# A change to a kernel

A Trainium2 kernel in raw Bass. Each change is traced through the code before it is run; then its result is given, and at the end why.

## The inputs

From the reference program:

~~~python
D_MODEL = 2048
BATCH = 1
SEQ = 256
DEPTH = 2
D_MIX = D_MODEL
ATT_GROUPS = ((128, 1), (512, 4), (2048, 16))
N_ATT_GROUPS = len(ATT_GROUPS)
ATT_WIDTH = D_MIX // 4
ATT_HEAD_DIM = 64
ATT_HEADS = ATT_WIDTH // ATT_HEAD_DIM
ATT_QKV = N_ATT_GROUPS * ATT_WIDTH
ROT_DIM = ATT_HEAD_DIM // 4
ROPE_THETA = 500000.0
ATT_BLOCK = 128
SGU_WIDTH = D_MIX // 4
SGU_GROUPS = 4
SGU_GROUP_DIM = SGU_WIDTH // SGU_GROUPS
SGU_CHUNK = 128
MLSTM_WIDTH = D_MIX - ATT_WIDTH - SGU_WIDTH
MLSTM_HEADS = 4
MLSTM_HEAD_DIM = MLSTM_WIDTH // MLSTM_HEADS
MLSTM_CHUNK = 128
CONV_WIDTH = 4
LN_EPS = 1e-5
SPLIT_SIZES = (
    ATT_QKV, ATT_QKV, ATT_QKV, ATT_WIDTH,
    SGU_WIDTH, SGU_WIDTH, SGU_WIDTH,
    MLSTM_WIDTH, MLSTM_WIDTH, MLSTM_WIDTH,
    MLSTM_WIDTH, MLSTM_WIDTH,
    MLSTM_HEADS, MLSTM_HEADS,
)
D_IN = sum(SPLIT_SIZES)
kernel_name = 'hybrid_dilated_attn_sgu_mlstm_deepnorm'
F32 = jnp.float32
_drawn_inputs = setup_inputs
def setup_inputs(seed: int = 0) -> dict:
    key = jax.random.key(seed)
    ks = jax.random.split(key, 16)
    beta = (8.0 * DEPTH) ** -0.25
    x = jax.random.normal(ks[0], (BATCH, SEQ, D_MODEL), F32)
    positions = jnp.broadcast_to(jnp.arange(SEQ, dtype=jnp.int32)[None, :], (BATCH, SEQ))
    w_in = jax.random.normal(ks[1], (DEPTH, D_MODEL, D_IN), F32) * D_MODEL ** -0.5
    sgu_ln_g = 1.0 + 0.1 * jax.random.normal(ks[2], (DEPTH, SGU_WIDTH), F32)
    sgu_ln_b = 0.1 * jax.random.normal(ks[3], (DEPTH, SGU_WIDTH), F32)
    w_spatial = jax.random.normal(ks[4], (DEPTH, SGU_GROUPS, SGU_CHUNK, SGU_CHUNK), F32) * SGU_CHUNK ** -0.5
    b_spatial = 1.0 + 0.1 * jax.random.normal(ks[5], (DEPTH, SGU_GROUPS, SGU_CHUNK), F32)
    conv_w = jax.random.normal(ks[6], (DEPTH, CONV_WIDTH, 2 * MLSTM_WIDTH), F32) * CONV_WIDTH ** -0.5
    conv_b = 0.01 * jax.random.normal(ks[7], (DEPTH, 2 * MLSTM_WIDTH), F32)
    b_igate = 0.1 * jax.random.normal(ks[8], (DEPTH, MLSTM_HEADS), F32)
    b_fgate = jnp.linspace(3.0, 6.0, MLSTM_HEADS, dtype=F32)[None, :] + 0.1 * jax.random.normal(ks[9], (DEPTH, MLSTM_HEADS), F32)
    head_norm_g = 1.0 + 0.1 * jax.random.normal(ks[10], (DEPTH, MLSTM_WIDTH), F32)
    w_out = jax.random.normal(ks[11], (DEPTH, D_MIX, D_MODEL), F32) * (D_MIX ** -0.5) * beta
    ln_g = 1.0 + 0.1 * jax.random.normal(ks[12], (DEPTH, D_MODEL), F32)
    ln_b = 0.1 * jax.random.normal(ks[13], (DEPTH, D_MODEL), F32)
    return {'x': x, 'positions': positions, 'w_in': w_in, 'sgu_ln_g': sgu_ln_g, 'sgu_ln_b': sgu_ln_b,
            'w_spatial': w_spatial, 'b_spatial': b_spatial, 'conv_w': conv_w, 'conv_b': conv_b,
            'b_igate': b_igate, 'b_fgate': b_fgate, 'head_norm_g': head_norm_g, 'w_out': w_out,
            'ln_g': ln_g, 'ln_b': ln_b}
def setup_inputs(seed=0):
    import zlib
    import numpy as np
    out = dict(_drawn_inputs(seed))
    spreads = {}
    factors = {'sgu_ln_g': 7.908,
     'sgu_ln_b': 8.0,
     'b_spatial': 5.623,
     'conv_b': 8.0,
     'b_igate': 64.0,
     'head_norm_g': 2.72}
    for name, (base, spread) in spreads.items():
        noise = np.random.default_rng([zlib.crc32(name.encode()), seed]).standard_normal(out[name].shape)
        drawn = base * np.exp(spread * noise) if base else spread * noise
        out[name] = __import__('jax').numpy.asarray(drawn.astype(out[name].dtype))
    for name, factor in factors.items():
        out[name] = (out[name] * factor).astype(out[name].dtype)
    return out
~~~

## The kernel

This version passes the check below. Parts that the changes do not touch are left out, as marked.

~~~python
from contextlib import ExitStack
import concourse.bass as bass
from concourse import mybir
F32, F32R, I32 = mybir.dt.float32, mybir.dt.float32r, mybir.dt.int32
ALU, ACT, AX = mybir.AluOpType, mybir.ActivationFunctionType, mybir.AxisListType
P = 128
DEPTH, SEQ, D = 2, 256, 2048
TT = SEQ // P
KT = D // P
BW = 512
KC = 2
CH = KT // KC
RING = 4
GROUPS, HEADS, HD = 3, 8, 64
DILATION = (1, 4, 16)
WINDOW = (128, 512, 2048)
PAIRS = HEADS // 2
ROT = 8
ROPE_THETA = 500000.0
MH, MD = 4, 256
SG, SGD = 4, 128
NG = 2 * MH
EPS = 1e-5
ALPHA = (2.0 * DEPTH) ** 0.25
SCALE = HD ** -0.5
MSCALE = MD ** -0.5
NEG = -3.0e38
N_PARAMS = 9
AQ, AK, AV, AG, SU, SV, SGATE, MQ, MK, MV, MO, MG = 0, 3, 6, 9, 10, 11, 12, 13, 15, 17, 19, 21
GATES = 23 * BW
N_LOOP = 1
N_SU, N_SV, N_CONV, N_MV, N_MG1, N_SG, N_OUT = 13, 14, 15, 19, 21, 22, 23
NBLK = 27
Q_GATES, Q_SU, Q_SV, Q_CONV, Q_MV, Q_MG1, Q_SG, Q_OUT = 13, 14, 15, 16, 20, 22, 23, 24
QBLK = 28
OUT_ORDER = (0, 1, 4, 5, 6, 7, 2, 3)
XP = D // BW
X_DVE, X_POOL = (3, 4, 5, 5), (0, 0, 1, 3)
class Own:
    def __init__(self, eng, sem):
        self.eng, self.sem, self.n = eng, sem, 0
    def __call__(self, ins):
        self.n += 1
        ins.then_inc(self.sem, 1)
        self.eng.wait_ge(self.sem, self.n)
def hybrid_layers(nc, x, positions, w_in, w_out, gate_bias, sgu_g, sgu_b, w_spatial, b_spatial,
                  conv_w, conv_b, head_g, ln_g, ln_b, out):
    with ExitStack() as ctx:
        def sb(name, shape, dt=F32):
            return ctx.enter_context(nc.sbuf_tensor(name, shape, dt))
        def sem(name):
            return ctx.enter_context(nc.semaphore(name))
# ... lines 53 to 55 left out
        xT_hi = sb("xT_hi", [P, KT, SEQ], F32R)
        xT_lo = sb("xT_lo", [P, KT, SEQ], F32R)
        xres = sb("xres", [P, TT, D])
        mix = sb("mix", [P, TT, D])
# ... lines 60 to 85 left out
        pos_i = sb("pos_i", [P, TT], I32)
# ... lines 87 to 116 left out
        gw_hi, gw_lo = (gw[:, 0:KT * 2 * NG].rearrange("p (k i g) -> p k i g", k=KT, i=2)[:, :, i, :]
                        for i in range(2))
        fold = sb("fold", [2 * NG, NG])
        gprod = z[0:2 * NG, 0, 0, 0:SEQ]
        gtmp = z[0:MH, 0, 1, 0:SEQ]
        grow = arena[0:MH, 7680:8192].rearrange("p (a t) -> p a t", a=2)
        gcum, ga, gmax, gm = (conv_y[0:MH, i // 2, i % 2, :] for i in range(4))
# ... lines 124 to 130 left out
        ps = [ctx.enter_context(nc.psum_tensor(f"ps{i}", [P, BW], F32)) for i in range(8)]
        w_landed = [sem(f"w_landed{i}") for i in range(RING)]
        w_hi_done, w_lo_done = sem("w_hi_done"), sem("w_lo_done")
        w_used = sem("w_used")
        tile1_ps = sem("tile1_ps")
        gates_ps = sem("gates_ps")
        z_act, z_dve = sem("z_act"), sem("z_dve")
        xt_ps, xt_hi, xt_lo = sem("xt_ps"), sem("xt_hi"), sem("xt_lo")
        x_landed = [sem(f"x_landed{i}") for i in range(XP)]
        pos_landed = sem("pos_landed")
        gw_landed, params, lngb_landed = sem("gw_landed"), sem("params"), sem("lngb_landed")
        gw_hi_done, gw_lo_done = sem("gw_hi_done"), sem("gw_lo_done")
        consts, tables = sem("consts"), sem("tables")
        own_dve, own_pool, own_act = sem("own_dve"), sem("own_pool"), sem("own_act")
# ... lines 145 to 161 left out
        mden_ps, mden_done, mnum_ps, h_done = sem("mden_ps"), sem("mden_done"), sem("mnum_ps"), sem("h_done")
        h_root, h_norm = sem("h_root"), sem("h_norm")
        mix_att, mix_ml = sem("mix_att"), sem("mix_ml")
        ln_stats, ln_root, ln_rstd, ln_norm = sem("ln_stats"), sem("ln_root"), sem("ln_rstd"), sem("ln_norm")
        x_dve, x_pool = sem("x_dve"), sem("x_pool")
        stored = sem("stored")
        def used(l, n, c):
            return (l * NBLK + n) * CH + c + 1 + RING
        def taken_act(l, q):
            return l * Q_OUT + q + 2
        def taken_dve(l, q):
            return l * QBLK + q + 3
        spots = iter(range(128))
        def carry_dve():
            at = next(spots)
            return nc.vector.tensor_copy(carried[0:1, at:at + 1], eps[0:1, 0:1])
        def carry_pool():
            at = next(spots)
            nc.gpsimd.tensor_tensor(carried[0:1, at:at + 1], sel[0:1, 0, 0:1], sel[0:1, 0, 0:1], ALU.mult)
        last_out = D // BW - 1
        block = ctx.enter_context(nc.Block())
        @block.sync
        def _(sp):
            sp.dma_start(pos_i[:], positions[0].rearrange("(t p) -> p t", p=P),
                         allow_slow_non_contiguous=True).then_inc(pos_landed, 16)
            for l in range(DEPTH):
                def load(w, n, col, order):
                    for c in range(CH):
                        sp.wait_ge(w_lo_done, (l * NBLK + n) * CH + (c + 1))
                        rows = order[c] * KC * P
                        sp.dma_start(w_raw[:, c % RING],
                                     w[l, rows:rows + KC * P, col:col + BW]
                                     .rearrange("(k p) n -> p k n", p=P)
                                     ).then_inc(w_landed[c % RING], 16)
                plain = tuple(range(CH))
                load(w_in, 0, AG * BW, plain)
                sp.wait_ge(gw_lo_done, l + 1)
                sp.dma_start(gw_raw[:], w_in[l, :, GATES:GATES + NG]
                             .rearrange("(k p) n -> p k n", p=P)).then_inc(gw_landed, 16)
                for g in range(GROUPS):
                    for j, col in enumerate((AQ, AK, AV, MO)):
                        load(w_in, N_LOOP + g * 4 + j, g * BW + col * BW, plain)
                for n, col in ((N_SU, SU), (N_SV, SV), (N_CONV, MQ), (N_CONV + 1, MQ + 1),
                               (N_CONV + 2, MK), (N_CONV + 3, MK + 1), (N_MV, MV), (N_MV + 1, MV + 1),
                               (N_MG1, MG + 1), (N_SG, SGATE)):
                    load(w_in, n, col * BW, plain)
                for i in range(D // BW):
                    load(w_out, N_OUT + i, i * BW, OUT_ORDER)
            for t, i, ready, n in ((1, 0, x_dve, 1), (1, 1, x_dve, 2), (0, 0, x_dve, 3), (1, 2, x_pool, 1),
                                   (0, 1, x_dve, 4), (1, 3, x_pool, 2), (0, 2, x_dve, 5), (0, 3, x_pool, 3)):
                sp.wait_ge(ready, DEPTH * (X_DVE if ready is x_dve else X_POOL)[-1] + n)
                c = slice(i * BW, (i + 1) * BW)
                sp.dma_start(out[0, t * P:(t + 1) * P, c], xres[:, t, c]).then_inc(stored, 16)
            sp.wait_ge(stored, TT * XP * 16)
        @block.tensor
        def _(pe):
            pe.sem_inc(w_used, RING)
            pe.wait_ge(consts, 1)
            for l in range(DEPTH):
                def chunks(n, q, s, c0, c1, order=tuple(range(CH)), tiles=tuple(range(TT))):
                    if c0 == 0:
                        pe.wait_ge(z_dve, taken_dve(l, q - 2))
                        if 2 <= q < Q_OUT + 2:
                            pe.wait_ge(z_act, taken_act(l, q - 2))
                    for c in range(c0, c1):
                        pe.wait_ge(w_lo_done, (l * NBLK + n) * CH + c + 1 + RING)
                        for k in range(KC):
                            for t in tiles:
                                for i, (a, b) in enumerate(((xT_hi, w_hi), (xT_hi, w_lo), (xT_lo, w_hi))):
                                    mm = pe.matmul(ps[2 * s + t][:], a[:, order[c] * KC + k, t * P:(t + 1) * P],
                                                   b[:, c % RING, k], start=(c + k + i == 0),
                                                   stop=(c == CH - 1 and k == KC - 1 and i == 2))
                        mm.then_inc(tile1_ps if tiles == (1,) else w_used, 1)
                def transposes(src, first, order, u, ready=()):
                    for sm, value in ready:
                        pe.wait_ge(sm, value)
                    if u >= 4:
                        pe.wait_ge(xt_lo, l * 2 * CH + first + u - 3)
                    for k in range(KC):
                        for t in range(TT):
                            at = order[u] * KC + k
                            tr = pe.transpose(ps[4 + u % 4][:, (k * TT + t) * P:(k * TT + t + 1) * P],
                                              src[:, t, at * P:(at + 1) * P], ident[:])
                    tr.then_inc(xt_ps, 1)
                def first_block(n, q, src, first, order, u0, ready):
                    for u in range(u0, 4):
                        transposes(src, first, order, u, ready.get(u, ()))
                    for c in range(CH):
                        pe.wait_ge(xt_lo, l * 2 * CH + first + c + 1)
                        chunks(n, q, 0, c, c + 1, order)
                        if c + 4 < CH:
                            transposes(src, first, order, c + 4, ready.get(c + 4, ()))
                first_block(0, 0, xres, 0, tuple(range(CH)), 0, {
                    2 * i: ((x_dve, l * X_DVE[-1] + X_DVE[i]),) +
                           (((x_pool, l * X_POOL[-1] + X_POOL[i]),) if X_POOL[i] else ())
                    for i in range(XP)})
                for g in range(GROUPS):
                    q0 = g * 4 + 1
                    pair = l * (GROUPS * PAIRS) + g * PAIRS
                    qk = l * (GROUPS * 2) + g * 2
                    def head_transposes(which):
                        pe.wait_ge(roped, qk + which + 1)
                        if which == 1:
                            pe.wait_ge(og_act, pair + 1)
                            pe.wait_ge(og_dve, pair + 1)
                        for m in range(PAIRS):
                            for t in range(TT):
                                at = ((m % 2) * TT + t) * P
                                tr = pe.transpose(ps[4 + 2 * which + m // 2][:, at:at + P],
                                                  z[:, which, t, m * P:(m + 1) * P], ident[:])
                        tr.then_inc(qk_ps, 1)
# ... lines 273 to 285 left out
                    def prob_transposes(p):
                        pe.wait_ge(probs, pair + p + 1)
                        pe.wait_ge(og_act, pair + p + 1)
                        pe.wait_ge(og_dve, pair + p + 1)
                        for h in range(2):
                            for i in range(3):
                                tr = pe.transpose(ps[6 + h][:, i * P:(i + 1) * P],
                                                  pr[:, p % 2, h, i * P:(i + 1) * P], ident[:])
                        tr.then_inc(pT_ps, 1)
# ... lines 295 to 401 left out
                def mlstm_scores(h):
                    if h < 2:
                        pe.wait_ge(conv_silu, (l + 1) * 8)
                        pe.wait_ge(conv_done, (l + 1) * 8)
                    else:
                        pe.wait_ge(msc_done, l * MH + h - 1)
                    for cols, s, t0 in ((slice(0, SEQ), 0, 0), (slice(SEQ, 3 * P), 1, P)):
                        for d in range(2):
                            mm = pe.matmul(ps[4 + h % 2][:, cols], qkT[:, 8 + 2 * h + d, s * P:(s + 1) * P],
                                           qkT[:, 2 * h + d, t0:SEQ], start=(d == 0), stop=(d == 1))
                    mm.then_inc(msc_ps, 1)
# ... lines 413 to 424 left out
                for h in range(MH):
# ... lines 426 to 435 left out
                    mm = pe.matmul(o[:, MD:2 * MD], scE[:, h, 2 * P:3 * P], vM[:, 1, v],
                                   start=False, stop=True)
                    mm.then_inc(mnum_ps, 1)
                chunks(N_MG1, Q_MG1, 0, 5, CH)
                chunks(N_SG, Q_SG, 1, 0, 4)
                transposes(mix, CH, OUT_ORDER, 0, ((mden_done, l + 1), (mix_att, l + 1)))
                transposes(mix, CH, OUT_ORDER, 1)
                chunks(N_SG, Q_SG, 1, 4, CH)
                first_block(N_OUT, Q_OUT, mix, CH, OUT_ORDER, 2, {
                    2: ((h_done, (l + 1) * MH), (mix_ml, l + 1)),
                    6: ((z_dve, taken_dve(l, Q_SG)),)})
                for i in range(1, last_out):
                    chunks(N_OUT + i, Q_OUT + i, i % 2, 0, CH, OUT_ORDER)
                last = (N_OUT + last_out, Q_OUT + last_out, last_out % 2)
                chunks(*last, 0, CH - RING, OUT_ORDER)
                for t in (1, 0):
                    chunks(*last, CH - RING, CH, OUT_ORDER, tiles=(t,))
        @block.scalar
        def _(act):
            own = Own(act, own_act)
            A = nc.scalar.activation
            for i in range(XP):
                c = slice(i * BW, (i + 1) * BW)
                act.dma_start(xres[:, :, c], x[0, :, c].rearrange("(t p) n -> p t n", p=P)
                              ).then_inc(x_landed[i], 16)
            act.wait_ge(tables, 1)
            A(sincos[:], ang[:], ACT.Sin).then_inc(tables, 1)
            act.sem_inc(z_act, 1)
            for l in range(DEPTH):
                def split(n, c0, c1):
                    for c in range(c0, c1):
                        act.wait_ge(w_landed[c % RING], ((l * NBLK + n) * (CH // RING) + c // RING + 1) * 16)
                        act.wait_ge(w_used, used(l, n, c - RING))
                        A(w_hi[:, c % RING], w_raw[:, c % RING], ACT.Copy).then_inc(w_hi_done, 1)
                def operand(n, c0, first, order, u0=0, u1=CH):
                    for u in range(u0, u1):
                        if u >= c0:
                            split(n, u, u + 1)
                        act.wait_ge(xt_ps, l * 2 * CH + first + u + 1)
                        A(xT_hi[:, order[u] * KC:(order[u] + 1) * KC, :],
                          ps[4 + u % 4][:].rearrange("p (k t) -> p k t", k=KC), ACT.Copy).then_inc(xt_hi, 1)
                operand(0, 0, 0, tuple(range(CH)))
                split(N_LOOP, 0, RING)
                act.wait_ge(gw_landed, (l + 1) * 16)
                A(gw_hi[:], gw_raw[:], ACT.Copy).then_inc(gw_hi_done, 1)
# ... lines 481 to 484 left out
                    def take(n, s, dst):
                        act.wait_ge(w_used, used(l, n, -1))
                        A(dst, ps[2 * s][:], ACT.Copy).then_inc(z_act, 1)
                    def transposed(which, dst):
                        act.wait_ge(qk_ps, qk + which + 1)
                        A(dst[:, 0:2, :], ps[4 + 2 * which][:].rearrange("p (m t) -> p m t", m=2),
                          ACT.Copy).then_inc(qkT_act, 1)
                    def exponentials(p):
                        act.wait_ge(masked, pair + p + 1)
                        for h in range(2):
                            for t, cols in ((0, slice(0, P)), (1, slice(P, 3 * P))):
                                e = A(pr[:, p % 2, h, cols], pr[:, p % 2, h, cols], ACT.Exp, scale=SCALE,
                                      bias=nmax[:, t, 2 * p + h:2 * p + h + 1],
                                      accum_out=ssum[:, t, 2 * p + h:2 * p + h + 1])
                        e.then_inc(probs, 1)
                    def prob_copy(p):
                        act.wait_ge(pT_ps, pair + p + 1)
                        A(pT[:, 0, :], ps[6][:, 0:3 * P], ACT.Copy).then_inc(pT_act, 1)
                    def output_copy(p):
                        act.wait_ge(pv_done, pair + p + 1)
                        A(og[:, :, 2 * p * HD:(2 * p + 1) * HD],
                          ps[6][:, 3 * P:4 * P].rearrange("p (t c) -> p t c", t=TT), ACT.Copy).then_inc(og_act, 1)
# ... lines 507 to 541 left out
                def take(n, s, dst):
                    act.wait_ge(w_used, used(l, n, -1))
                    A(dst, ps[2 * s][:], ACT.Copy).then_inc(z_act, 1)
# ... lines 545 to 606 left out
                act.wait_ge(z_dve, taken_dve(l, Q_MG1))
                A(mix[:, 1, 3 * BW:4 * BW], mix[:, 1, 3 * BW:4 * BW], ACT.Silu).then_inc(mg_silu, 1)
                split(N_SG, 4, 8)
                operand(N_OUT, RING, CH, OUT_ORDER, 0, 2)
                split(N_OUT, 0, 4)
                operand(N_OUT, RING, CH, OUT_ORDER, 2, 4)
                act.wait_ge(w_used, used(l, N_OUT, -1))
                A(mix[:, 0, BW:2 * BW], ps[2][:], ACT.Silu)
                A(mix[:, 1, BW:2 * BW], ps[3][:], ACT.Silu).then_inc(z_act, 1)
                operand(N_OUT, RING, CH, OUT_ORDER, 4, CH)
                for i in range(1, D // BW):
                    split(N_OUT + i, 0, 8)
                for i, (t, pieces) in enumerate(((1, (2, 3)), (0, (3,)))):
                    act.wait_ge(ln_stats, l * TT + i + 1)
                    A(rstd[:, 0, t, 0:1], mv[:, t, 0, 1:2], ACT.Sqrt, bias=eps[:]).then_inc(ln_root, 1)
                    c = xres[:, t, pieces[0] * BW:D]
                    own(A(c, c, ACT.Identity, bias=nmean[:, t:t + 1], scale=one[:]))
                    act.wait_ge(ln_rstd, l * TT + i + 1)
                    for p in pieces:
                        c = xres[:, t, p * BW:(p + 1) * BW]
                        A(c, c, ACT.Copy, scale=rstd[:, 1, t, 0:1]).then_inc(ln_norm, 1)
        @block.vector
        def _(dve):
            own = Own(dve, own_dve)
            V = nc.vector
# ... lines 632 to 659 left out
            for g in range(GROUPS):
                own(TS(dist_and, dist[:], DILATION[g] - 1, None, ALU.bitwise_and))
                f = TS(masks[:, g, :], dist_and, 0.0, NEG, ALU.not_equal, ALU.mult)
                own(f) if g < GROUPS - 1 else f.then_inc(tables, 1)
            for l in range(DEPTH):
                def split(n, c0, c1):
                    for c in range(c0, c1):
                        dve.wait_ge(w_hi_done, (l * NBLK + n) * CH + c + 1)
                        TTn(w_lo[:, c % RING], w_raw[:, c % RING], w_hi[:, c % RING].bitcast(F32),
                            ALU.subtract).then_inc(w_lo_done, 1)
                def operand(n, c0, first, order, u0=0, u1=CH):
                    for u in range(u0, u1):
                        if u >= c0:
                            split(n, u, u + 1)
                        dve.wait_ge(xt_hi, l * 2 * CH + first + u + 1)
                        k = slice(order[u] * KC, (order[u] + 1) * KC)
                        TTn(xT_lo[:, k, :], ps[4 + u % 4][:].rearrange("p (k t) -> p k t", k=KC),
                            xT_hi[:, k, :].bitcast(F32), ALU.subtract).then_inc(xt_lo, 1)
                def take(n, s, dst):
                    dve.wait_ge(w_used, used(l, n, -1))
                    V.tensor_copy(dst, ps[2 * s + 1][:]).then_inc(z_dve, 1)
                operand(0, 0, 0, tuple(range(CH)))
                split(N_LOOP, 0, RING)
                dve.wait_ge(gw_hi_done, l + 1)
                TTn(gw_lo[:], gw_raw[:], gw_hi[:].bitcast(F32), ALU.subtract).then_inc(gw_lo_done, 1)
# ... lines 685 to 688 left out
                    def transposed(which, dst):
                        dve.wait_ge(qk_ps, qk + which + 1)
                        V.tensor_copy(dst[:, 2:4, :], ps[5 + 2 * which][:].rearrange("p (m t) -> p m t", m=2)
                                      ).then_inc(qkT_dve, 1)
# ... lines 693 to 708 left out
                    def prob_copy(p):
                        dve.wait_ge(pT_ps, pair + p + 1)
                        V.tensor_copy(pT[:, 1, :], ps[7][:, 0:3 * P]).then_inc(pT_dve, 1)
                    def output_copy(p):
                        dve.wait_ge(pv_done, pair + p + 1)
                        V.tensor_copy(og[:, :, (2 * p + 1) * HD:(2 * p + 2) * HD],
                                      ps[7][:, 3 * P:4 * P].rearrange("p (t c) -> p t c", t=TT)).then_inc(og_dve, 1)
# ... lines 716 to 835 left out
                    def at(t):
                        return store[:, 1 + h // 2, t, (h % 2) * MD:(h % 2 + 1) * MD]
# ... lines 838 to 873 left out
                split(N_SG, 3, 4)
                take(N_SG, 0, mix[:, 1, 3 * BW:4 * BW])
                split(N_SG, 4, 8)
                operand(N_OUT, RING, CH, OUT_ORDER, 0, 2)
                split(N_OUT, 0, 4)
                operand(N_OUT, RING, CH, OUT_ORDER, 2, 4)
                dve.wait_ge(z_act, taken_act(l, Q_SG))
                TTn(mix[:, :, BW:2 * BW], mix[:, :, BW:2 * BW], su[:], ALU.mult).then_inc(z_dve, 1)
                operand(N_OUT, RING, CH, OUT_ORDER, 4, CH)
                def residual(i, t):
                    c = xres[:, t, i * BW:(i + 1) * BW]
                    return STT(c, c, ALPHA, ps[2 * (i % 2) + t][:], ALU.mult, ALU.add)
                def statistics(i, t):
                    return V.bn_stats(stats[:, t, i, :], xres[:, t, i * BW:(i + 1) * BW])
                for i in range(last_out):
                    split(N_OUT + i + 1, 0, 4)
# ... lines 890 to 897 left out
                for i, (t, finished, pieces) in enumerate((
# ... lines 899 to 911 left out
                    def centred(c):
                        return STT(xres[:, t, c], xres[:, t, c], mv[:, t, 0, 0:1], lngb[:, 0, c],
                                   ALU.subtract, ALU.mult)
# ... lines 915 to 918 left out
                    for p in range(pieces):
                        if p == 1:
                            own(centred(slice(BW, pieces * BW)))
                        c = slice(p * BW, (p + 1) * BW)
                        STT(xres[:, t, c], xres[:, t, c], rstd[:, 1, t, 0:1], lngb[:, 1, c],
                            ALU.mult, ALU.add).then_inc(x_dve, 1)
        @block.gpsimd
        def _(pool):
            own = Own(pool, own_pool)
            G = nc.gpsimd
# ... lines 929 to 933 left out
                            pattern=[[-1, MH], [0, P]], channel_multiplier=1)
            G.iota(dist[:, 0:P], pattern=[[-1, P]], base=0, channel_multiplier=1)
            G.iota(dist[:, P:3 * P], pattern=[[-1, 2 * P]], base=P, channel_multiplier=1).then_inc(consts, 1)
            for i in range(XP):
                pool.wait_ge(x_landed[i], 16)
                for ready, count in ((x_dve, X_DVE), (x_pool, X_POOL)):
                    n = count[i] - (count[i - 1] if i else 0)
                    if n:
                        pool.sem_inc(ready, n)
            pool.wait_ge(tables, 3)
            for cols, base in ((slice(0, P), 0), (slice(P, 3 * P), P)):
                n = cols.stop - cols.start
# ... lines 946 to 953 left out
            pool.sem_inc(merged, 1)
            pool.sem_inc(og_act, 1)
            for l in range(DEPTH):
                pool.wait_ge(x_dve, (l + 1) * X_DVE[-1])
                carry_pool()
                def load(dst, src):
                    pool.dma_start(dst, src).then_inc(params, 16)
                def row(w, c0, c1):
                    return w[l, c0:c1].partition_broadcast(P)
# ... lines 963 to 982 left out
                        def halves(t):
                            return z[:, which, t, :].rearrange("p (h c) -> p h c", c=HD)
                        def trig(i, t):
                            return sincos[:, i, t, :].unsqueeze(1).to_broadcast([P, HEADS, ROT])
# ... lines 987 to 1008 left out
                    def heads(v, t):
                        return v[:, t, :].rearrange("p (h c) -> p h c", c=HD)
                    def by_head(f, t):
                        return f[:, t, :].unsqueeze(2).to_broadcast([P, HEADS, HD])
# ... lines 1013 to 1066 left out
def kernel(x, positions, w_in, sgu_ln_g, sgu_ln_b, w_spatial, b_spatial, conv_w, conv_b,
# ... lines 1068 to 1070 left out
    from concourse.bass_utils import run_bass_kernel_spmd
    nc = bacc.Bacc("TRN2", target_bir_lowering=False, num_devices=1)
    arrays = {
        "x": x, "positions": positions, "w_in": w_in, "w_out": w_out,
        "gate_bias": np.stack([b_igate, b_fgate], axis=2),
        "sgu_g": sgu_ln_g, "sgu_b": sgu_ln_b,
        "w_spatial": np.transpose(w_spatial, (0, 2, 1, 3)),
# ... lines 1078 to 1083 left out
    args = [nc.dram_tensor(k, v.shape, mybir.dt.from_np(v.dtype), kind="ExternalInput").ap()
            for k, v in arrays.items()]
    out = nc.dram_tensor("out_dram", (1, SEQ, D), F32, kind="ExternalOutput").ap()
# ... lines 1087 to 1090 left out
~~~

## The check

Each version is built for the chip and then run in the instruction-level simulator with its race detector on. The run must end, and the outputs must be finite and agree with the reference within bounds. A version can fail by a data race, a semaphore race, a deadlock, NaN or inf, wrong values, a read of memory that it has not written, or a refusal by the build. The simulator fills memory that was never written with NaN and refuses most reads of bytes that still belong to an earlier tile.

## Change 1, to the kernel above

~~~diff
--- before.py
+++ after.py
@@ -35,7 +35,10 @@
 QBLK = 28
 OUT_ORDER = (0, 1, 4, 5, 6, 7, 2, 3)
 XP = D // BW
-X_DVE, X_POOL = (3, 4, 5, 5), (0, 0, 1, 3)
+X_DVE, X_POOL = 5, 3
+X1 = (("d", 1), ("d", 2), ("p", 1), ("p", 2))
+X0 = (("d", 3), ("d", 4), ("d", 5), ("p", 3))
+UNITS = tuple((c, 1, 2) for c in range(4)) + tuple((c, 0, 1) for c in range(4)) + tuple((c, 0, 2) for c in range(4, 8))
 class Own:
     def __init__(self, eng, sem):
         self.eng, self.sem, self.n = eng, sem, 0
@@ -43,7 +46,7 @@
         self.n += 1
         ins.then_inc(self.sem, 1)
         self.eng.wait_ge(self.sem, self.n)
-def hybrid_layers(nc, x, positions, w_in, w_out, gate_bias, sgu_g, sgu_b, w_spatial, b_spatial,
+def hybrid_layers(nc, x, x_t, positions, w_in, w_out, gate_bias, sgu_g, sgu_b, w_spatial, b_spatial,
                   conv_w, conv_b, head_g, ln_g, ln_b, out):
     with ExitStack() as ctx:
         def sb(name, shape, dt=F32):
@@ -117,6 +120,7 @@
         gw_hi, gw_lo = (gw[:, 0:KT * 2 * NG].rearrange("p (k i g) -> p k i g", k=KT, i=2)[:, :, i, :]
                         for i in range(2))
         fold = sb("fold", [2 * NG, NG])
+        xt_raw = mix[:].rearrange("p a (b t) -> p (a b) t", t=SEQ)
         gprod = z[0:2 * NG, 0, 0, 0:SEQ]
         gtmp = z[0:MH, 0, 1, 0:SEQ]
         grow = arena[0:MH, 7680:8192].rearrange("p (a t) -> p a t", a=2)
@@ -137,6 +141,7 @@
         z_act, z_dve = sem("z_act"), sem("z_dve")
         xt_ps, xt_hi, xt_lo = sem("xt_ps"), sem("xt_hi"), sem("xt_lo")
         x_landed = [sem(f"x_landed{i}") for i in range(XP)]
+        xt_landed = [sem(f"xt_landed{c}") for c in range(CH)]
         pos_landed = sem("pos_landed")
         gw_landed, params, lngb_landed = sem("gw_landed"), sem("params"), sem("lngb_landed")
         gw_hi_done, gw_lo_done = sem("gw_hi_done"), sem("gw_lo_done")
@@ -178,15 +183,20 @@
         def carry_pool():
             at = next(spots)
             nc.gpsimd.tensor_tensor(carried[0:1, at:at + 1], sel[0:1, 0, 0:1], sel[0:1, 0, 0:1], ALU.mult)
+        def xt_first(l):
+            return 0 if l == 0 else (CH + CH) + (l - 1) * (CH + len(UNITS))
+        def mix_first(l):
+            return CH if l == 0 else xt_first(l) + len(UNITS)
         last_out = D // BW - 1
         block = ctx.enter_context(nc.Block())
         @block.sync
         def _(sp):
-            sp.dma_start(pos_i[:], positions[0].rearrange("(t p) -> p t", p=P),
-                         allow_slow_non_contiguous=True).then_inc(pos_landed, 16)
             for l in range(DEPTH):
                 def load(w, n, col, order):
                     for c in range(CH):
+                        if l == 0 and n == 0:
+                            sp.dma_start(xt_raw[:, c * KC:(c + 1) * KC, :], x_t[:, c * KC:(c + 1) * KC, :]
+                                         ).then_inc(xt_landed[c], 16)
                         sp.wait_ge(w_lo_done, (l * NBLK + n) * CH + (c + 1))
                         rows = order[c] * KC * P
                         sp.dma_start(w_raw[:, c % RING],
@@ -209,7 +219,7 @@
                     load(w_out, N_OUT + i, i * BW, OUT_ORDER)
             for t, i, ready, n in ((1, 0, x_dve, 1), (1, 1, x_dve, 2), (0, 0, x_dve, 3), (1, 2, x_pool, 1),
                                    (0, 1, x_dve, 4), (1, 3, x_pool, 2), (0, 2, x_dve, 5), (0, 3, x_pool, 3)):
-                sp.wait_ge(ready, DEPTH * (X_DVE if ready is x_dve else X_POOL)[-1] + n)
+                sp.wait_ge(ready, (DEPTH - 1) * (X_DVE if ready is x_dve else X_POOL) + n)
                 c = slice(i * BW, (i + 1) * BW)
                 sp.dma_start(out[0, t * P:(t + 1) * P, c], xres[:, t, c]).then_inc(stored, 16)
             sp.wait_ge(stored, TT * XP * 16)
@@ -218,7 +228,7 @@
             pe.sem_inc(w_used, RING)
             pe.wait_ge(consts, 1)
             for l in range(DEPTH):
-                def chunks(n, q, s, c0, c1, order=tuple(range(CH)), tiles=tuple(range(TT))):
+                def chunks(n, q, s, c0, c1, order=tuple(range(CH)), tiles=tuple(range(TT)), done=w_used):
                     if c0 == 0:
                         pe.wait_ge(z_dve, taken_dve(l, q - 2))
                         if 2 <= q < Q_OUT + 2:
@@ -231,30 +241,67 @@
                                     mm = pe.matmul(ps[2 * s + t][:], a[:, order[c] * KC + k, t * P:(t + 1) * P],
                                                    b[:, c % RING, k], start=(c + k + i == 0),
                                                    stop=(c == CH - 1 and k == KC - 1 and i == 2))
-                        mm.then_inc(tile1_ps if tiles == (1,) else w_used, 1)
-                def transposes(src, first, order, u, ready=()):
+                        if done is not None:
+                            mm.then_inc(done, 1)
+                def transposes(src, base, order, u, i, t0=0, t1=TT, ready=()):
                     for sm, value in ready:
                         pe.wait_ge(sm, value)
-                    if u >= 4:
-                        pe.wait_ge(xt_lo, l * 2 * CH + first + u - 3)
+                    if i >= 4:
+                        pe.wait_ge(xt_lo, base + i - 3)
                     for k in range(KC):
-                        for t in range(TT):
+                        for t in range(t0, t1):
                             at = order[u] * KC + k
-                            tr = pe.transpose(ps[4 + u % 4][:, (k * TT + t) * P:(k * TT + t + 1) * P],
+                            to = k * (t1 - t0) + t - t0
+                            tr = pe.transpose(ps[4 + i % 4][:, to * P:(to + 1) * P],
                                               src[:, t, at * P:(at + 1) * P], ident[:])
                     tr.then_inc(xt_ps, 1)
-                def first_block(n, q, src, first, order, u0, ready):
+                def out_block(n, q, src, base, order, u0, ready):
                     for u in range(u0, 4):
-                        transposes(src, first, order, u, ready.get(u, ()))
+                        transposes(src, base, order, u, u, ready=ready.get(u, ()))
                     for c in range(CH):
-                        pe.wait_ge(xt_lo, l * 2 * CH + first + c + 1)
+                        pe.wait_ge(xt_lo, base + c + 1)
                         chunks(n, q, 0, c, c + 1, order)
                         if c + 4 < CH:
-                            transposes(src, first, order, c + 4, ready.get(c + 4, ()))
-                first_block(0, 0, xres, 0, tuple(range(CH)), 0, {
-                    2 * i: ((x_dve, l * X_DVE[-1] + X_DVE[i]),) +
-                           (((x_pool, l * X_POOL[-1] + X_POOL[i]),) if X_POOL[i] else ())
-                    for i in range(XP)})
+                            transposes(src, base, order, c + 4, c + 4, ready=ready.get(c + 4, ()))
+                def unit(i):
+                    u, t0, t1 = UNITS[i]
+                    ready = []
+                    for t in range(t0, t1):
+                        if u % 2 == 0:
+                            kind, n = (X0, X1)[t][u // 2]
+                            ready.append((x_dve, (l - 1) * X_DVE + n) if kind == "d"
+                                         else (x_pool, (l - 1) * X_POOL + n))
+                    transposes(xres, xt_first(l), plain, u, i, t0, t1, ready)
+                plain = tuple(range(CH))
+                if l == 0:
+                    pe.sem_inc(xt_ps, CH)
+                    for c in range(CH):
+                        pe.wait_ge(xt_lo, c + 1)
+                        chunks(0, 0, 0, c, c + 1)
+                else:
+                    def of_tile(c, t):
+                        pe.wait_ge(xt_lo, xt_first(l) + (c + 1 if t else c + 5))
+                        chunks(0, 0, 0, c, c + 1, tiles=(t,), done=w_used if t == 0 else None)
+                    unit(2)
+                    of_tile(0, 1)
+                    unit(3)
+                    of_tile(1, 1)
+                    of_tile(2, 1)
+                    unit(4)
+                    of_tile(3, 1)
+                    unit(5)
+                    of_tile(0, 0)
+                    unit(6)
+                    of_tile(1, 0)
+                    unit(7)
+                    of_tile(2, 0)
+                    unit(8)
+                    of_tile(3, 0)
+                    for c in range(4, CH):
+                        if c + 5 < 12:
+                            unit(c + 5)
+                        pe.wait_ge(xt_lo, xt_first(l) + c + 5)
+                        chunks(0, 0, 0, c, c + 1)
                 for g in range(GROUPS):
                     q0 = g * 4 + 1
                     pair = l * (GROUPS * PAIRS) + g * PAIRS
@@ -438,43 +485,67 @@
                     mm.then_inc(mnum_ps, 1)
                 chunks(N_MG1, Q_MG1, 0, 5, CH)
                 chunks(N_SG, Q_SG, 1, 0, 4)
-                transposes(mix, CH, OUT_ORDER, 0, ((mden_done, l + 1), (mix_att, l + 1)))
-                transposes(mix, CH, OUT_ORDER, 1)
+                transposes(mix, mix_first(l), OUT_ORDER, 0, 0, ready=((mden_done, l + 1), (mix_att, l + 1)))
+                transposes(mix, mix_first(l), OUT_ORDER, 1, 1)
                 chunks(N_SG, Q_SG, 1, 4, CH)
-                first_block(N_OUT, Q_OUT, mix, CH, OUT_ORDER, 2, {
+                out_block(N_OUT, Q_OUT, mix, mix_first(l), OUT_ORDER, 2, {
                     2: ((h_done, (l + 1) * MH), (mix_ml, l + 1)),
                     6: ((z_dve, taken_dve(l, Q_SG)),)})
                 for i in range(1, last_out):
                     chunks(N_OUT + i, Q_OUT + i, i % 2, 0, CH, OUT_ORDER)
                 last = (N_OUT + last_out, Q_OUT + last_out, last_out % 2)
                 chunks(*last, 0, CH - RING, OUT_ORDER)
-                for t in (1, 0):
-                    chunks(*last, CH - RING, CH, OUT_ORDER, tiles=(t,))
+                chunks(*last, CH - RING, CH, OUT_ORDER, tiles=(1,), done=tile1_ps)
+                if l == DEPTH - 1:
+                    chunks(*last, CH - RING, CH, OUT_ORDER, tiles=(0,))
+                else:
+                    chunks(*last, CH - RING, CH - 1, OUT_ORDER, tiles=(0,))
+                    transposes(xres, xt_first(l + 1), plain, 0, 0, 1, 2, ((x_dve, l * X_DVE + X1[0][1]),))
+                    transposes(xres, xt_first(l + 1), plain, 1, 1, 1, 2)
+                    chunks(*last, CH - 1, CH, OUT_ORDER, tiles=(0,))
         @block.scalar
         def _(act):
             own = Own(act, own_act)
             A = nc.scalar.activation
-            for i in range(XP):
-                c = slice(i * BW, (i + 1) * BW)
-                act.dma_start(xres[:, :, c], x[0, :, c].rearrange("(t p) n -> p t n", p=P)
-                              ).then_inc(x_landed[i], 16)
+            act.dma_start(pos_i[:], positions[0].rearrange("(t p) -> p t", p=P),
+                          allow_slow_non_contiguous=True).then_inc(pos_landed, 16)
             act.wait_ge(tables, 1)
             A(sincos[:], ang[:], ACT.Sin).then_inc(tables, 1)
             act.sem_inc(z_act, 1)
             for l in range(DEPTH):
-                def split(n, c0, c1):
+                def split(n, c0, c1, l=l):
                     for c in range(c0, c1):
                         act.wait_ge(w_landed[c % RING], ((l * NBLK + n) * (CH // RING) + c // RING + 1) * 16)
                         act.wait_ge(w_used, used(l, n, c - RING))
                         A(w_hi[:, c % RING], w_raw[:, c % RING], ACT.Copy).then_inc(w_hi_done, 1)
-                def operand(n, c0, first, order, u0=0, u1=CH):
+                def operand(base, order, u, i, t0=0, t1=TT):
+                    act.wait_ge(xt_ps, base + i + 1)
+                    A(xT_hi[:, order[u] * KC:(order[u] + 1) * KC, t0 * P:t1 * P],
+                      ps[4 + i % 4][:, 0:KC * (t1 - t0) * P].rearrange("p (k t) -> p k t", k=KC),
+                      ACT.Copy).then_inc(xt_hi, 1)
+                def unit(i):
+                    operand(xt_first(l), range(CH), UNITS[i][0], i, *UNITS[i][1:])
+                def mix_units(u0, u1):
                     for u in range(u0, u1):
-                        if u >= c0:
-                            split(n, u, u + 1)
-                        act.wait_ge(xt_ps, l * 2 * CH + first + u + 1)
-                        A(xT_hi[:, order[u] * KC:(order[u] + 1) * KC, :],
-                          ps[4 + u % 4][:].rearrange("p (k t) -> p k t", k=KC), ACT.Copy).then_inc(xt_hi, 1)
-                operand(0, 0, 0, tuple(range(CH)))
+                        if u >= RING:
+                            split(N_OUT, u, u + 1)
+                        operand(mix_first(l), OUT_ORDER, u, u)
+                if l == 0:
+                    for c in range(CH):
+                        split(0, c, c + 1)
+                        act.wait_ge(xt_landed[c], 16)
+                        A(xT_hi[:, c * KC:(c + 1) * KC, :], xt_raw[:, c * KC:(c + 1) * KC, :], ACT.Copy
+                          ).then_inc(xt_hi, 1)
+                    for i in range(XP):
+                        c = slice(i * BW, (i + 1) * BW)
+                        act.dma_start(xres[:, :, c], x[0, :, c].rearrange("(t p) n -> p t n", p=P)
+                                      ).then_inc(x_landed[i], 16)
+                else:
+                    for i in range(4, 8):
+                        unit(i)
+                    for c in range(4, CH):
+                        split(0, c, c + 1)
+                        unit(c + 4)
                 split(N_LOOP, 0, RING)
                 act.wait_ge(gw_landed, (l + 1) * 16)
                 A(gw_hi[:], gw_raw[:], ACT.Copy).then_inc(gw_hi_done, 1)
@@ -607,15 +678,17 @@
                 act.wait_ge(z_dve, taken_dve(l, Q_MG1))
                 A(mix[:, 1, 3 * BW:4 * BW], mix[:, 1, 3 * BW:4 * BW], ACT.Silu).then_inc(mg_silu, 1)
                 split(N_SG, 4, 8)
-                operand(N_OUT, RING, CH, OUT_ORDER, 0, 2)
+                mix_units(0, 2)
                 split(N_OUT, 0, 4)
-                operand(N_OUT, RING, CH, OUT_ORDER, 2, 4)
+                mix_units(2, 4)
                 act.wait_ge(w_used, used(l, N_OUT, -1))
                 A(mix[:, 0, BW:2 * BW], ps[2][:], ACT.Silu)
                 A(mix[:, 1, BW:2 * BW], ps[3][:], ACT.Silu).then_inc(z_act, 1)
-                operand(N_OUT, RING, CH, OUT_ORDER, 4, CH)
+                mix_units(4, CH)
                 for i in range(1, D // BW):
                     split(N_OUT + i, 0, 8)
+                def next_unit(i):
+                    operand(xt_first(l + 1), range(CH), UNITS[i][0], i, *UNITS[i][1:])
                 for i, (t, pieces) in enumerate(((1, (2, 3)), (0, (3,)))):
                     act.wait_ge(ln_stats, l * TT + i + 1)
                     A(rstd[:, 0, t, 0:1], mv[:, t, 0, 1:2], ACT.Sqrt, bias=eps[:]).then_inc(ln_root, 1)
@@ -625,6 +698,17 @@
                     for p in pieces:
                         c = xres[:, t, p * BW:(p + 1) * BW]
                         A(c, c, ACT.Copy, scale=rstd[:, 1, t, 0:1]).then_inc(ln_norm, 1)
+                    if l < DEPTH - 1:
+                        if t == 1:
+                            split(0, 0, 1, l + 1)
+                            next_unit(0)
+                            next_unit(1)
+                            split(0, 1, 2, l + 1)
+                            split(0, 2, 3, l + 1)
+                        else:
+                            next_unit(2)
+                            next_unit(3)
+                            split(0, 3, 4, l + 1)
         @block.vector
         def _(dve):
             own = Own(dve, own_dve)
@@ -662,23 +746,40 @@
                 f = TS(masks[:, g, :], dist_and, 0.0, NEG, ALU.not_equal, ALU.mult)
                 own(f) if g < GROUPS - 1 else f.then_inc(tables, 1)
             for l in range(DEPTH):
-                def split(n, c0, c1):
+                def split(n, c0, c1, l=l):
                     for c in range(c0, c1):
                         dve.wait_ge(w_hi_done, (l * NBLK + n) * CH + c + 1)
                         TTn(w_lo[:, c % RING], w_raw[:, c % RING], w_hi[:, c % RING].bitcast(F32),
                             ALU.subtract).then_inc(w_lo_done, 1)
-                def operand(n, c0, first, order, u0=0, u1=CH):
+                def operand(base, order, u, i, t0=0, t1=TT):
+                    dve.wait_ge(xt_hi, base + i + 1)
+                    k = slice(order[u] * KC, (order[u] + 1) * KC)
+                    TTn(xT_lo[:, k, t0 * P:t1 * P],
+                        ps[4 + i % 4][:, 0:KC * (t1 - t0) * P].rearrange("p (k t) -> p k t", k=KC),
+                        xT_hi[:, k, t0 * P:t1 * P].bitcast(F32), ALU.subtract).then_inc(xt_lo, 1)
+                def unit(i):
+                    operand(xt_first(l), range(CH), UNITS[i][0], i, *UNITS[i][1:])
+                def mix_units(u0, u1):
                     for u in range(u0, u1):
-                        if u >= c0:
-                            split(n, u, u + 1)
-                        dve.wait_ge(xt_hi, l * 2 * CH + first + u + 1)
-                        k = slice(order[u] * KC, (order[u] + 1) * KC)
-                        TTn(xT_lo[:, k, :], ps[4 + u % 4][:].rearrange("p (k t) -> p k t", k=KC),
-                            xT_hi[:, k, :].bitcast(F32), ALU.subtract).then_inc(xt_lo, 1)
+                        if u >= RING:
+                            split(N_OUT, u, u + 1)
+                        operand(mix_first(l), OUT_ORDER, u, u)
                 def take(n, s, dst):
                     dve.wait_ge(w_used, used(l, n, -1))
                     V.tensor_copy(dst, ps[2 * s + 1][:]).then_inc(z_dve, 1)
-                operand(0, 0, 0, tuple(range(CH)))
+                if l == 0:
+                    for c in range(CH):
+                        split(0, c, c + 1)
+                        k = slice(c * KC, (c + 1) * KC)
+                        dve.wait_ge(xt_hi, c + 1)
+                        TTn(xT_lo[:, k, :], xt_raw[:, k, :], xT_hi[:, k, :].bitcast(F32), ALU.subtract
+                            ).then_inc(xt_lo, 1)
+                else:
+                    for i in range(4, 8):
+                        unit(i)
+                    for c in range(4, CH):
+                        split(0, c, c + 1)
+                        unit(c + 4)
                 split(N_LOOP, 0, RING)
                 dve.wait_ge(gw_hi_done, l + 1)
                 TTn(gw_lo[:], gw_raw[:], gw_hi[:].bitcast(F32), ALU.subtract).then_inc(gw_lo_done, 1)
@@ -874,15 +975,19 @@
                 split(N_SG, 3, 4)
                 take(N_SG, 0, mix[:, 1, 3 * BW:4 * BW])
                 split(N_SG, 4, 8)
-                operand(N_OUT, RING, CH, OUT_ORDER, 0, 2)
+                mix_units(0, 2)
                 split(N_OUT, 0, 4)
-                operand(N_OUT, RING, CH, OUT_ORDER, 2, 4)
+                mix_units(2, 4)
                 dve.wait_ge(z_act, taken_act(l, Q_SG))
                 TTn(mix[:, :, BW:2 * BW], mix[:, :, BW:2 * BW], su[:], ALU.mult).then_inc(z_dve, 1)
-                operand(N_OUT, RING, CH, OUT_ORDER, 4, CH)
+                mix_units(4, CH)
                 def residual(i, t):
+                    if l == 0 and t == 0:
+                        dve.wait_ge(x_landed[i], 16)
                     c = xres[:, t, i * BW:(i + 1) * BW]
                     return STT(c, c, ALPHA, ps[2 * (i % 2) + t][:], ALU.mult, ALU.add)
+                def next_unit(i):
+                    operand(xt_first(l + 1), range(CH), UNITS[i][0], i, *UNITS[i][1:])
                 def statistics(i, t):
                     return V.bn_stats(stats[:, t, i, :], xres[:, t, i * BW:(i + 1) * BW])
                 for i in range(last_out):
@@ -922,6 +1027,17 @@
                         c = slice(p * BW, (p + 1) * BW)
                         STT(xres[:, t, c], xres[:, t, c], rstd[:, 1, t, 0:1], lngb[:, 1, c],
                             ALU.mult, ALU.add).then_inc(x_dve, 1)
+                        if l < DEPTH - 1 and p == 0:
+                            if t == 1:
+                                split(0, 0, 1, l + 1)
+                                next_unit(0)
+                                next_unit(1)
+                            else:
+                                next_unit(2)
+                                next_unit(3)
+                                split(0, 2, 3, l + 1)
+                    if l < DEPTH - 1:
+                        split(0, 1, 2, l + 1) if t else split(0, 3, 4, l + 1)
         @block.gpsimd
         def _(pool):
             own = Own(pool, own_pool)
@@ -934,12 +1050,6 @@
                             pattern=[[-1, MH], [0, P]], channel_multiplier=1)
             G.iota(dist[:, 0:P], pattern=[[-1, P]], base=0, channel_multiplier=1)
             G.iota(dist[:, P:3 * P], pattern=[[-1, 2 * P]], base=P, channel_multiplier=1).then_inc(consts, 1)
-            for i in range(XP):
-                pool.wait_ge(x_landed[i], 16)
-                for ready, count in ((x_dve, X_DVE), (x_pool, X_POOL)):
-                    n = count[i] - (count[i - 1] if i else 0)
-                    if n:
-                        pool.sem_inc(ready, n)
             pool.wait_ge(tables, 3)
             for cols, base in ((slice(0, P), 0), (slice(P, 3 * P), P)):
                 n = cols.stop - cols.start
@@ -954,7 +1064,8 @@
             pool.sem_inc(merged, 1)
             pool.sem_inc(og_act, 1)
             for l in range(DEPTH):
-                pool.wait_ge(x_dve, (l + 1) * X_DVE[-1])
+                if l:
+                    pool.wait_ge(x_dve, l * X_DVE)
                 carry_pool()
                 def load(dst, src):
                     pool.dma_start(dst, src).then_inc(params, 16)
@@ -1071,7 +1182,9 @@
     from concourse.bass_utils import run_bass_kernel_spmd
     nc = bacc.Bacc("TRN2", target_bir_lowering=False, num_devices=1)
     arrays = {
-        "x": x, "positions": positions, "w_in": w_in, "w_out": w_out,
+        "x": x,
+        "x_t": np.transpose(np.reshape(x, (SEQ, KT, P)), (2, 1, 0)),
+        "positions": positions, "w_in": w_in, "w_out": w_out,
         "gate_bias": np.stack([b_igate, b_fgate], axis=2),
         "sgu_g": sgu_ln_g, "sgu_b": sgu_ln_b,
         "w_spatial": np.transpose(w_spatial, (0, 2, 1, 3)),
~~~

### Trace

1. The diff, in order.
- `X_DVE, X_POOL` become ints; `X1`, `X0` and `UNITS` (12 units) are new.
- `x_t` becomes an argument; `xt_raw` views `mix` as [128, 16, 256]; `xt_landed` has 8 semaphores; `xt_first` and `mix_first` give bases.
- SP: the position load leaves; eight `x_t` loads join block 0; the final waits use `(DEPTH - 1)`.
- PE: `chunks` gains `done`; `transposes` takes a tile range and bank index; layer 1's block 0 is split by tile; two units are issued inside layer 0's last block.
- ACT: positions come first; `xres` loads move into layer 0; splits and units of layer 1 are pulled into the layer norm.
- DVE: the mirror of that, and `residual` waits on `x_landed[i]` if `l == 0 and t == 0`.
- Pool: the `x_landed` block is removed and the `x_dve` wait becomes `if l`. Host: `x_t`.

2. Host and view. `np.reshape(x, (SEQ, KT, P))` transposed `(2, 1, 0)` is [128, 16, 256], with element (p, k, t) equal to x[t, 128k+p]. `mix` [128, 2, 2048] with t=256 gives 2*8=16 rows of 256, so shapes match. Dictionary order x, x_t, positions matches the signature. Closed.

3. Bases. Is any count off? Layer 0: `pe.sem_inc(xt_ps, CH)` gives 8, and eight mix transposes make 16; `xt_hi` and `xt_lo` also get 8+8. `xt_first(1)`=16, then 12 units, and `mix_first(1)`=28. Units 0 and 1 are issued by layer 0's PE code, units 2 to 11 by layer 1's. All agree.

4. Layer 0's block 0. ACT: `split(0, c, c + 1)`, `act.wait_ge(xt_landed[c], 16)`, then the `xT_hi` copy. DVE waits `xt_hi` c+1 before reading `xt_raw`, so it follows the landing too. PE waits `xt_lo` c+1. At c=4, ACT's split waits `used(0,0,0)`=5, which PE's chunk 0 raises after its initial 4. No cycle. A later take into `mix` waits on w_used past block 0's last chunk, and PE reached that only after `xt_lo` 8, so the alias is closed on that path.

5. Layer boundary, weights. ACT's early `split(0, 0, 1, l + 1)` waits `used(1, 0, -4)`=217, the value after chunk 4 of block 26 on tile 0 (26*8+4+5). Slot 0's last reader is that chunk. Chunks 1, 2, 3 wait 218, 219, 220. ACT splits 0,1,2 then 3; DVE splits 0, 1 then 2, 3, so `w_hi_done` and `w_lo_done` keep their numbering.

6. Boundary, transposes. PE issues chunks 4 to 6 of tile 0, waits `x_dve` 1, transposes into banks 4 and 5, then runs chunk 7. Does DVE need chunk 7 first? Its tile-1 work goes by tile 1; the first `x_dve` increment precedes `split(0, 0, 1, l + 1)`. No cycle in the printed lines. Banks 4 and 5 were drained, since `out_block` waits `xt_lo` up to base+8. Writing `xT` tile 1 is safe: the Trainium skill's TensorE page says matmuls complete in program order, so tile 1's reads precede the `xt_ps` increment.

7. Layer 1 block 0. `unit(2)` waits `x_dve` 2; `unit(4)` waits `xt_lo` 17 and `x_dve` 3; `unit(8)` waits `x_dve` 5 and `x_pool` 1; `unit(10)` waits `x_pool` 3 and 2. SP's store list assigns the same numbers to the same pieces. `of_tile(0, 1)` waits z_dve 29, which frees banks 0 and 1. `of_tile(2, 1)` needs chunk 2's `w_lo`, made by DVE after units 2 and 3, which PE issued earlier. `of_tile(c, 0)` waits 16+c+5, exactly unit c+4. Only tile 0 raises `w_used`, after tile 1 in queue order. Each tile owns a bank, so `start` clears nothing of the other's. Closed.

8. The removed Pool block. It turned `x_landed` into `x_dve`/`x_pool` counts that the old PE transposes awaited, so all `xres` readers in layer 0 came after the loads. Now PE's layer 0 does not read `xres`. ACT starts four DMAs, each `.then_inc(x_landed[i], 16)`. The first users become `residual`, which reads and writes `xres[:, t, i * BW:(i + 1) * BW]`. Each load covers both tiles of its column block.

9. Question: does every residual of layer 0 follow its load? The only printed wait is `if l == 0 and t == 0: dve.wait_ge(x_landed[i], 16)`. For i=0 to 2 the call loop is partly left out; with tile 0 first, tile 1 inherits the wait on the in-order DVE sequencer.

10. For i=3 the order is reversed. PE runs the last four chunks with `tiles=(1,), done=tile1_ps` first; ACT's loop is `((1, (2, 3)), (0, (3,)))`; in DVE's `for i, (t, finished, pieces)` the tile-1 trip comes first, because `x_dve` 1 and 2 are tile 1's and 3 to 5 tile 0's. The body that calls the residual is partly left out, but tile 1's statistics need its fourth piece before `ln_stats` 1, so `residual(3, 1)` precedes `residual(3, 0)`. With t=1 the condition is false, so no wait on `x_landed[3]` has yet run.

11. Does another wait cover it? The loop over `last_out`=3 waits at most on `x_landed[0..2]`. ACT starts load 3 after load 2, each with its own semaphore, so load 2's semaphore says nothing of load 3. `tile1_ps` follows weights and `mix`, neither derived from `xres`. Pool's wait on `x_landed[i]` is deleted, and ACT never waits on those semaphores in printed lines. So DVE's read and write of `xres[:, 1, 1536:2048]` is unordered with the DMA write. In time the load is likely to have landed long before, so the values may well be right; the ordering is missing all the same.

12. The rest. The final stores wait `(DEPTH - 1) * 5 + n` and `* 3 + n`, matching the removed initial counts. `pos_landed` is now raised from ACT before `act.wait_ge(tables, 1)`, so no cycle. Pool's `carry_pool` at layer 0 needs no x. New operands are SBUF or PSUM on DVE, ACT and PE, all reachable.

13. Forecast: the single fault is the missing order between ACT's fourth x load and `residual(3, 1)` in layer 0. It depends on no schedule for a detector that follows semaphores. The doubt is the left-out calling lines. A data race is expected, with nothing earlier.

Verdict before the run: it fails with a data race (chance of passing: 15 in 100).

### Result

The version failed with a data race.

~~~text
RaceCondition: Single-core race (core 0)
READ(xres) without proper synchronization with prior op WRITE(xres) that updates x_landed3 to 16, but this READ only waited on x_landed3 >= 0. The prior op is SDMA packets on HWDGE queue of Activation (qActDynamicHW) engines 0,1,2,3,4,5,6,7,8,9,10,11,12,13,14,15 (#4 on engine 0).
Prior Instruction I-7884 : ACT DMACopy out=[dt.float32@xres_set+1536:[[4096, 128], [2048, 2], [1, 512]]] in=[dt.float32@x_dram_set+1536:[[2048, 128], [262144, 2], [1, 512]]] queue=qActDynamicHW mode=Copy oob_is_err=True cce_op=AluOpType.bypass single_packet=False ant_dge_precooked=True  update:S[x_landed3]+=16
Current Instruction I-10663 : DVE TensorScalarPtr wait:S[tile1_ps]>=4 out=[dt.float32@xres_set+3584:[[4096, 128], [1, 512]]] in=[dt.float32@xres_set+3584:[[4096, 128], [1, 512]], 1.4142135623730951, dt.float32@ps3_set:[[512, 128], [1, 512]]] op0=AluOpType.mult reverse0=False op1=AluOpType.add reverse1=False apply_transpose=False is_tensor_scalar_addr=False is_scalar_tensor_tensor=True is_tensor_tensor_scan=False negate_second_output=False  update:S[own_dve]++1
~~~

## Trying a fix

Steps 10 and 11 found it: ACT's I-7884 raises `x_landed3`; DVE's I-10663 is `residual(3, 1)` (3584 = 2048 + 1536, `ps3`), which waited only on `tile1_ps`. The repair needs that wait for either tile; other printed `xres` users follow the residuals.

~~~diff
--- before.py
+++ after.py
@@ -983,5 +983,5 @@
                 mix_units(4, CH)
                 def residual(i, t):
-                    if l == 0 and t == 0:
+                    if l == 0:
                         dve.wait_ge(x_landed[i], 16)
                     c = xres[:, t, i * BW:(i + 1) * BW]
~~~

Every layer-0 residual now waits for its column block's full count of 16, whichever tile comes first, and later `xres` users inherit the order from DVE. The waits change no count. ACT starts the loads after block 0, before its layer-norm work, and they depend on nothing later, so no cycle is added. The remaining risk is a second fault at the layer boundary, where early splits and transposes meet left-out lines; the printed counts there agree. Chance of passing: 88 in 100.

The patched version passed the check.

The run confirms that the added order removes the race and that no second fault shows in the check; the patched version was not run on a chip. The patch cures the fault: DVE's first access to each column block follows the full count of its load. The wait on the second tile of a block is already satisfied, so it adds no order. No part of the change is given up.

## Why change 1 failed

The deciding rule is the one on the Trainium skill's DMA page: only the full completion count shows that a DMA's data has landed, and an issuing engine's DMAs need not complete in order. Before the change, Pool's waits on every `x_landed[i]`, passed on through `x_dve` and `x_pool` to PE's transposes, protected the residuals.

On a chip the order is truly missing, but the load is issued early in the layer and has likely landed; it was not run on a chip.

The trace in hindsight. The forecast was right, by the true cause; steps 10 and 11 decided it. Step 8 is false in "Now PE's layer 0 does not read `xres`": at `l == 0` PE issues `transposes(xres, xt_first(l + 1), plain, 0, 0, 1, 2, ...)` and the next unit, as step 6 itself says. Those reads wait on `x_dve` and so follow `residual`; the finding stands. Step 7's "Only tile 0 raises `w_used`" holds for chunks 0 to 3; in chunks 4 to 7 the last matmul, which raises it, is tile 1's.

Steps 9 and 10 rested on left-out calling lines; the message confirms that `residual(3, 1)` ran with `x_landed3` unawaited, settling the doubt in step 13. The patched version, which differs in one line, supports the boundary and weight counts of steps 5 to 7 in the simulator.

To carry over. When a change moves a DMA wait from a shared gate to the first user and keys it on a loop index, check each block's visiting order, above all a last block that runs its tiles in reverse.
